# A change to a kernel

A Trainium2 kernel in raw Bass. Each change is traced through the code before it is run; then its result is given, and at the end why.

## The inputs

From the reference program:

~~~python
D_MODEL = 2048
BATCH = 1
SEQ = 1024
DEPTH = 1
D_MIX = D_MODEL
D_CONV = D_MIX // 2
CONV_GROUPS = 8
CONV_WIDTH = 31
D_SSD = D_MIX - D_CONV
SSD_HEAD_DIM = 64
SSD_HEADS = D_SSD // SSD_HEAD_DIM
SSD_GROUPS = 2
SSD_STATE = 128
SSD_CONV_WIDTH = 4
SSD_CHUNK = 128
SSD_XBC = D_SSD + 2 * SSD_GROUPS * SSD_STATE
D_IN_TOTAL = 2 * D_CONV + D_SSD + SSD_XBC + SSD_HEADS
N_EXPERTS = 32
N_EXPERT_GROUPS = 8
EXPERTS_PER_GROUP = N_EXPERTS // N_EXPERT_GROUPS
TOP_K = 2
D_EXPERT = 512
MOE_BLOCK = 128
EPS = 1e-6
kernel_name = "hymba_conformer_ssd_grouped_moe_adaln"
_drawn_inputs = setup_inputs
def setup_inputs(seed: int = 0) -> dict:
    key = jax.random.key(seed)
    ks = jax.random.split(key, 26)
    f32 = jnp.float32
    n = lambda k, s, sc: jax.random.normal(k, s, f32) * sc
    gn = SSD_GROUPS * SSD_STATE
    dt0 = jnp.exp(jax.random.uniform(ks[13], (DEPTH, SSD_HEADS), f32)
                  * (np.log(0.1) - np.log(1e-3)) + np.log(1e-3))
    return {
        "x": n(ks[0], (BATCH, SEQ, D_MODEL), 1.0),
        "c": n(ks[1], (BATCH, D_MODEL), 1.0),
        "w_mod": n(ks[2], (DEPTH, D_MODEL, 6 * D_MODEL), 0.5 * D_MODEL ** -0.5),
        "b_mod": n(ks[3], (DEPTH, 6 * D_MODEL), 0.02),
        "norm1_w": 1.0 + n(ks[4], (DEPTH, D_MODEL), 0.02),
        "w_in": n(ks[5], (DEPTH, D_MODEL, D_IN_TOTAL), D_MODEL ** -0.5),
        "conv_dw_w": n(ks[6], (DEPTH, CONV_WIDTH, D_CONV), CONV_WIDTH ** -0.5),
        "conv_dw_b": n(ks[7], (DEPTH, D_CONV), 0.02),
        "conv_ln_w": 1.0 + n(ks[8], (DEPTH, D_CONV), 0.02),
        "conv_ln_b": n(ks[9], (DEPTH, D_CONV), 0.02),
        "ssd_conv_w": n(ks[10], (DEPTH, SSD_CONV_WIDTH, SSD_XBC), SSD_CONV_WIDTH ** -0.5),
        "ssd_conv_b": n(ks[11], (DEPTH, SSD_XBC), 0.02),
        "a_log": jnp.log(jax.random.uniform(ks[12], (DEPTH, SSD_HEADS), f32, 1.0, 16.0)),
        "dt_bias": dt0 + jnp.log(-jnp.expm1(-dt0)),
        "d_skip": 1.0 + n(ks[14], (DEPTH, SSD_HEADS), 0.02),
        "ssd_norm_w": 1.0 + n(ks[15], (DEPTH, D_SSD), 0.02),
        "w_out": n(ks[16], (DEPTH, D_MIX, D_MODEL), D_MIX ** -0.5),
        "norm2_w": 1.0 + n(ks[17], (DEPTH, D_MODEL), 0.02),
        "w_router": n(ks[18], (D_MODEL, N_EXPERTS), D_MODEL ** -0.5),
        "router_bias": n(ks[19], (N_EXPERTS,), 0.01),
        "w_gate": n(ks[20], (DEPTH, N_EXPERTS, D_MODEL, D_EXPERT), D_MODEL ** -0.5),
        "w_up": n(ks[21], (DEPTH, N_EXPERTS, D_MODEL, D_EXPERT), D_MODEL ** -0.5),
        "w_down": n(ks[22], (DEPTH, N_EXPERTS, D_EXPERT, D_MODEL), D_EXPERT ** -0.5),
        "final_norm_w": 1.0 + n(ks[23], (D_MODEL,), 0.02),
    }
def setup_inputs(seed=0):
    import zlib
    import numpy as np
    out = dict(_drawn_inputs(seed))
    spreads = {}
    factors = {'norm1_w': 3.723,
     'conv_dw_b': 13.842,
     'conv_ln_w': 21.635,
     'conv_ln_b': 23.286,
     'ssd_conv_b': 10.229,
     'd_skip': 51.264,
     'ssd_norm_w': 18.681,
     'final_norm_w': 8.13,
     'norm2_w': 4.422}
    for name, (base, spread) in spreads.items():
        noise = np.random.default_rng([zlib.crc32(name.encode()), seed]).standard_normal(out[name].shape)
        drawn = base * np.exp(spread * noise) if base else spread * noise
        out[name] = __import__('jax').numpy.asarray(drawn.astype(out[name].dtype))
    for name, factor in factors.items():
        out[name] = (out[name] * factor).astype(out[name].dtype)
    return out
~~~

## The kernel

This version passes the check below. Parts that the changes do not touch are left out, as marked.

~~~python
from contextlib import ExitStack
import numpy as np
import concourse.bass as bass
from concourse import mybir
F32 = mybir.dt.float32
U32 = mybir.dt.uint32
I32 = mybir.dt.int32
F32R = mybir.dt.float32r
ALU = mybir.AluOpType
ACT = mybir.ActivationFunctionType
X = mybir.AxisListType.X
ds = bass.ds
P = 128
D = 2048
KT = D // P
SEQ = 1024
TT = SEQ // P
DC = 1024
DS = 1024
CT = DC // P
TAPS = 31
STAPS = 4
# ... lines 23 to 34 left out
MAX_ITEMS = 2 * SEQ // BLK + E - 1
# ... lines 36 to 41 left out
    def __init__(self, eng, sem, base=0):
        self.eng, self.sem, self.base, self.n = eng, sem, base, 0
# ... lines 44 to 47 left out
def hybrid_layer(nc, x, c, w_mod, b_mod, norm1_w, w_in, conv_dw_w, conv_dw_b, conv_ln_w, conv_ln_b,
# ... lines 49 to 55 left out
    ycv_d = scratch("ycv_d", (CT, P, SEQ))
    zs_d = scratch("zs_d", (CT, P, SEQ))
    xbc_d = scratch("xbc_d", (XT, P, SEQ))
# ... lines 59 to 62 left out
    x1_d = scratch("x1_d", (SEQ, D))
    h2_d = scratch("h2_d", (SEQ, D))
    nitems_d = scratch("nitems_d", (1, 4 + E // 4), I32)
    top = ExitStack()
    sems = {}
    def sem(name):
        assert name not in sems
        sems[name] = nc.alloc_semaphore(name=name)
        return sems[name]
# ... lines 72 to 75 left out
    def sb(stack, name, shape, dt=F32):
        return stack.enter_context(nc.sbuf_tensor(name, shape, dt))
# ... lines 78 to 80 left out
        return row_of(v).broadcast_to((P, n))
    with top:
        ps = top.enter_context(nc.psum_tensor("ps", [P, 8 * 512], F32))
# ... lines 84 to 90 stand in the diff
        epsc = sb(top, "epsc", [P, 1])
        vecs_at = nc.sbuf_base
        vecs = sb(top, "vecs", [P, XT, NV])
        dtt = sb(top, "dtt", [P, TT, H])
        da = sb(top, "da", [P, TT, H])
        gw = sb(top, "gw", [P, TT, 2])
        ssqp = sb(top, "ssqp", [P, TT, 4])
        cact = sb(top, "cact", [P, KT])
        ph01 = ExitStack()
        h_at = nc.sbuf_base
        hT = sb(ph01, "hT", [P, KT, SEQ])
        hl = nc.alloc_sbuf_tensor_at("hl", [P, KT, SEQ], F32R, offset=h_at)
        sh1 = sb(ph01, "sh1", [P, KT])
        sc1 = sb(ph01, "sc1", [P, KT])
        NA, NB = CT, XT // 3
        EARLY, LATE, CHUNKS = 5, 6, 7
        MOD_COLS = (2 * D, 4 * D, 3 * D, 5 * D)
        with ExitStack() as st:
            hh_at = nc.sbuf_base
            hh = sb(st, "hh", [P, KT, SEQ], F32R)
            wraw_i = sb(st, "wraw_i", [P, 3, 8, P])
            wih = sb(st, "wih", [P, 3, 8, P], F32R)
            wil_at = nc.sbuf_base
            wil = sb(st, "wil", [P, 3, 8, P], F32R)
            slot_at = nc.sbuf_base
            wm2 = sb(st, "wm2", [P, 2, 1024])
            macc2 = sb(st, "macc2", [P, 1024])
            sg = sb(st, "sg", [P, SEQ])
            sq_at = nc.sbuf_base
            sq = sb(st, "sq", [P, SEQ])
            acc_at = nc.sbuf_base
            acc = sb(st, "acc", [P, SEQ])
# ... lines 123 to 131 stand in the diff
            ssq = sb(st, "ssq", [P, TT])
            std = sb(st, "std", [P, TT])
            rstd = sb(st, "rstd", [P, TT])
            dsk = sb(st, "dsk", [P, H])
            xin = nc.alloc_sbuf_tensor_at("xin", [P, TT, D], F32, offset=hh_at)
            wmA = nc.alloc_sbuf_tensor_at("wmA", [P, 4, 1024], F32, offset=slot_at)
            wmB = nc.alloc_sbuf_tensor_at("wmB", [P, 4, 1024], F32, offset=hh_at + 12 * SEQ * 4)
            wmC = nc.alloc_sbuf_tensor_at("wmC", [P, 1, 1024], F32, offset=u_at)
            wmD = nc.alloc_sbuf_tensor_at("wmD", [P, 3, 1024], F32, offset=wil_at)
            mrows = nc.alloc_sbuf_tensor_at("mrows", [P, 512], F32, offset=u_at + 4096)
            junk = nc.alloc_sbuf_tensor_at("junk", [P, D], mybir.dt.bfloat16, offset=sq_at)
            vrow = nc.alloc_sbuf_tensor_at("vrow", [V_D, XBC], F32, offset=acc_at)
            mrow = nc.alloc_sbuf_tensor_at("mrow", [3 * KT, P], F32, offset=acc_at + XBC * 4)
# ... lines 145 to 150 stand in the diff
            dtb = sb(st, "dtb", [P, H])
            acol = sb(st, "acol", [P, H])
            s_const = sem("const_ready")
            s_cl, s_ml3, s_vrow, s_vz = sem("c_loaded"), sem("mod_rows_loaded"), sem("vrow_loaded"), sem("vrow_zeroed")
            s_cact = sem("c_activated")
# ... lines 156 to 161 stand in the diff
            s_mcol, s_vtr, s_colv, s_mods = sem("mod_columns"), sem("vecs_transposed"), sem("mod_rows_read"), sem("mods_ready")
            dx = [dd[:, TT * H * n:TT * H * (n + 1)].rearrange("p (j h) -> p j h", h=H) for n in range(8)]
            s_da, s_cs0, s_csr, s_cse, s_cst, s_dcs = (sem("da_ready"), sem("cs_summed"), sem("cs_copied"), sem("cs_exp_ready"),
# ... lines 165 to 173 left out
            s_dtl, s_sig, s_u, s_z, s_conv = (sem("dt_inputs_loaded"), sem("g_sigmoid"), sem("u_ready"),
                                              sem("z_silu"), sem("conv_done"))
            s_mean, s_d, s_sq, s_var, s_sd, s_nrm = (sem("mean_done"), sem("centred"), sem("squared"),
                                                     sem("var_done"), sem("sd_done"), sem("normed"))
            s_y, s_zs, s_ys, s_ms = sem("conv_out"), sem("z_stored"), sem("y_stored"), sem("modp_stored")
# ... lines 179 to 220 left out
            def evacuate_x(eng, copy, j, done):
                for q in range(4):
                    eng.wait_ge(s_xtr, 4 * j + q + 1)
                    at = xt_bank(4 * j + q)
                    copy(hT[:, 4 * q:4 * q + 4, j * P:(j + 1) * P],
                         ps[:, at:at + 512].rearrange("p (a b) -> p a b", b=P)).then_inc(done, 1)
            ys_at = [h_at + 1152]
            def over(name, shape, dt=F32, size=4):
                t = nc.alloc_sbuf_tensor_at(name, shape, dt, offset=ys_at[0])
# ... lines 230 to 233 left out
            wraw_o = nc.alloc_sbuf_tensor_at("wraw_o", [P, 3, 512], F32, offset=wro_at)
# ... lines 235 to 255 left out
            assert ys_at[0] <= dd_at
# ... lines 257 to 398 left out
            def ssd_scalar(act):
                def copy_z(j):
# ... lines 401 to 403 left out
                    act.activation(zt[:, j % 2, :], ps[:, BANK_X:BANK_X + DS], ACT.Copy).then_inc(s_zc, 1)
                def copy_b(j):
# ... lines 406 to 408 left out
                    act.activation(btok[:, j % 2, :, :].rearrange("p g n -> p (g n)"),
                                   ps[:, BANK_C + 2 * P:BANK_C + 4 * P], ACT.Copy).then_inc(s_bt, 1)
                def decay(j, g):
# ... lines 412 to 415 left out
                    for h in range(8 * g, 8 * g + 8):
                        ins = act.activation(ee[:, j % 3, h, :], csb[:, j % 3, h, :], ACT.Relu, scale=-1.0,
# ... lines 418 to 421 left out
                    act.activation(e, e, ACT.Exp, scale=-1.0).then_inc(s_ee, 1)
                def squares(j):
# ... lines 424 to 429 left out
                    act.activation(ystd[:, j, :], yssq[:, j, :], ACT.Sqrt, bias=epsc[:], scale=1.0 / (4 * P)).then_inc(s_sd2, 1)
                def round_y(j, g):
                    act.wait_ge(s_ytr, 2 * j + g + 1)
                    act.activation(toks(0, g, j), tiles(ps[:, BANK_T:BANK_T + 512]), ACT.Copy).then_inc(s_hi, 1)
# ... lines 434 to 459 left out
            def ssd_vector(dve):
# ... lines 461 to 475 left out
                def lower(j, g):
                    dve.wait_ge(s_hi, 2 * j + g + 1)
                    dve.tensor_tensor(toks(1, g, j), tiles(ps[:, BANK_T:BANK_T + 512]), toks(0, g, j).bitcast(F32),
                                      ALU.subtract).then_inc(s_lo, 1)
# ... lines 480 to 523 left out
            with nc.Block() as block:
                @block.sync
                def _(sp):
                    for j in range(TT):
                        sp.dma_start(xin[:, j, :], x[j * P:(j + 1) * P, :]).then_inc(s_x[j], 16)
                    def first(k):
# ... lines 530 to 542 left out
                    for n in range(NPART * KT):
# ... lines 544 to 546 left out
                        if n in (9, 12, 15):
                            first((n - 9) // 3)
                        if n in (KT + 8, KT + 12, 2 * KT):
                            first(3 + (KT + 8, KT + 12, 2 * KT).index(n))
# ... lines 551 to 565 left out
                    ssd_sync(sp)
                @block.gpsimd
                def _(pool):
# ... lines 569 to 580 stand in the diff
                                       base=0, pattern=[[1, P]], channel_multiplier=-1).then_inc(s_const, 1)
                    pool.affine_select(out=tris[:], in_=tris[:], compare_op=ALU.is_gt, fill=0.0,
                                       base=0, pattern=[[1, P]], channel_multiplier=-1).then_inc(s_const, 1)
                    pool.wait_ge(s_mcol, NPART)
                    pool.memset(u[:, 0:TAPS - 1], 0.0).then_inc(s_pz, 1)
                    pool.memset(xpad[:, 0:STAPS - 1], 0.0).then_inc(s_pz, 1)
# ... lines 587 to 590 left out
                    for r in range(CHUNKS * KT):
# ... lines 592 to 594 left out
                        if r == EARLY * NA + 2:
                            pool.wait_ge(s_conv, NA)
# ... lines 597 to 612 left out
                def round_w(act, k, it):
# ... lines 614 to 616 left out
                    act.activation(wih[:, s, :, :], wraw_i[:, s, :, :], ACT.Copy).then_inc(s_wr, 1)
                def split_w(dve, k, it):
                    s = k % 3
                    dve.wait_ge(s_wr, 6 * it + k + 1)
                    dve.tensor_tensor(wil[:, s, :, :], wraw_i[:, s, :, :], wih[:, s, :, :].bitcast(F32),
                                      ALU.subtract).then_inc(s_wsp[s], 1)
# ... lines 623 to 634 left out
                def first_proj(pe, r, t):
# ... lines 636 to 641 left out
                                             x_[:, t, 512 * h:512 * h + 512],
                                             start=(t == 0 and n == 0), stop=(t == KT - 1 and n == 2))
                    if t % 8 == 7:
# ... lines 645 to 663 stand in the diff
                        if i == 0 and part == 1:
                            pe.wait_ge(s_zb, 2)
                        if i == 0 and part >= 2:
# ... lines 667 to 680 left out
                    for j in range(TT):
# ... lines 682 to 695 left out
                        if j == TT - 2:
# ... lines 697 to 699 left out
                                             vrow[:, ct * P:(ct + 1) * P], ident[0:V_D, 0:V_D])
                            pe.wait_ge(s_ml3, 48)
                            wait_xt_bank_free(pe, 4 * TT - 6)
                            pe.transpose(ps[:, xt_bank(4 * TT):xt_bank(4 * TT) + 3 * KT], mrow[:],
                                         ident[0:3 * KT, 0:3 * KT]).then_inc(s_vtr, 1)
                    pe.wait_ge(s_pick, 1)
                    mod_columns(0)
                    pe.wait_ge(s_xea, 4 * TT - 4 * len(EVAC_BY_VECTOR))
                    pe.wait_ge(s_xed, 4 * len(EVAC_BY_VECTOR))
                    for part in range(NPART):
                        units = [(r, t) for r in range(3) for t in range(PT * part, PT * part + PT)]
                        for i, (r, t) in enumerate(units):
                            first_proj(pe, r, t)
                            if part < NPART - 1 and i < KT // 2 and i % 2 == 1:
                                mod_pair(part + 1, i - 1)
# ... lines 715 to 733 stand in the diff
                        for h in range(2):
                            for t in range(KT):
# ... lines 736 to 740 left out
                    def dt_columns():
                        pe.wait_ge(s_dtc, 1)
                        for j in range(TT):
                            last = pe.transpose(ps[:, 3584 + j * H:3584 + (j + 1) * H], sq[0:H, j * P:(j + 1) * P], ident[0:H, 0:H])
                        last.then_inc(s_dtt, 1)
                    def da_sums():
# ... lines 747 to 749 left out
                        pe.matmul(ps[:, 3200:3328], ones[:], rhs, start=True, stop=True)
                        pe.matmul(ps[:, 3328:3456], rhs, tri[:], start=True, stop=True).then_inc(s_cs0, 1)
                    for n in range(3, XT):
# ... lines 753 to 756 left out
                        if n == 11:
                            da_sums()
# ... lines 759 to 768 stand in the diff
                def act_finish(act, n, tile):
                    act.wait_ge(s_nrm, n)
                    act.activation(sq[:], dd[:], ACT.Silu, scale=vecs[:, tile, V_LNW:V_LNW + 1].rearrange("p a b -> p (a b)"),
                                   bias=vecs[:, tile, V_LNB:V_LNB + 1].rearrange("p a b -> p (a b)")).then_inc(s_y, 1)
                    act.wait_ge(s_y, n)
                    act.dma_start(ycv_d[tile, :, :].rearrange("a p n -> (a p) n"), sq[:]).then_inc(s_ys, 16)
# ... lines 775 to 784 left out
                def act_pad(act, r, it):
                    tile_done(act, r, it + NA)
                    act.wait_ge(s_cb, 3 * it + r)
                    act.activation(xpad[:, STAPS - 1:], ps[:, 1024 * r:1024 * r + 1024], ACT.Copy).then_inc(s_pad, 1)
                def act_xbc(act, r, it):
# ... lines 790 to 792 left out
                    act.activation(sg[:], acc[:], ACT.Silu).then_inc(s_xo, 1)
# ... lines 794 to 796 left out
                def _(act):
                    act.dma_start(ccol[:], c.rearrange("a (p t) -> (a p) t", t=KT)).then_inc(s_cl, 16)
                    for n, src in enumerate((b_mod[0, 0:D], b_mod[0, D:2 * D], norm1_w[0])):
                        act.dma_start(mrow[n * KT:(n + 1) * KT, :], src.rearrange("(t p) -> t p", p=P)).then_inc(s_ml3, 16)
                    act.wait_ge(s_vz, 1)
                    rows = [(V_TAP, TAPS, DC, conv_dw_w[0]), (V_CB, 1, DC, conv_dw_b), (V_LNW, 1, DC, conv_ln_w),
                            (V_LNB, 1, DC, conv_ln_b), (V_STAP, STAPS, XBC, ssd_conv_w[0]), (V_SB, 1, XBC, ssd_conv_b),
                            (V_SNW, 1, DS, ssd_norm_w)]
                    for r, n, w, src in rows:
                        act.dma_start(vrow[r:r + n, 0:w], src).then_inc(s_vrow, 16)
# ... lines 807 to 813 stand in the diff
                            if j > 0:
                                act.wait_ge(s_sqd, j)
                            act.activation(junk[:], xin[:, j, :], ACT.Square, accum_out=ssq[:, j:j + 1]).then_inc(s_sqd, 1)
                        act.wait_ge(s_sqd, 4 * g + 4)
                        act.activation(std[:, 4 * g:4 * g + 4], ssq[:, 4 * g:4 * g + 4], ACT.Sqrt, bias=epsc[:],
                                       scale=1.0 / D).then_inc(s_std, 1)
                    for j in range(TT):
                        if j not in EVAC_BY_VECTOR:
                            evacuate_x(act, lambda dst, src: act.activation(dst, src, ACT.Copy), j, s_xea)
                    for k in range(3):
                        round_w(act, k, 0)
                    def round_h(t):
                        act.wait_ge(s_mt, t + 1)
                        act.activation(hh[:, t, :], htmp[t % 3][:], ACT.Copy).then_inc(s_mh, 1)
# ... lines 828 to 834 left out
                    def conv_step(it, first=False, last=False):
                        n = it
                        round_w(act, 0, it + 1)
                        if not first:
                            act_square(act, n)
                        round_w(act, 1, it + 1)
                        if not first:
# ... lines 842 to 844 left out
                        if not first:
# ... lines 846 to 848 left out
                            act_pad(act, 0, 0)
                        else:
# ... lines 851 to 856 stand in the diff
                        conv_step(it)
# ... lines 858 to 864 stand in the diff
                    act.dma_start(wdt, wi_v[:, :, COL_DT:COL_DT + H], allow_slow_non_contiguous=True).then_inc(s_dtl, 16)
                    round_w(act, 2, NA + 1)
# ... lines 867 to 870 left out
                    act.activation(wdh[:], wdt, ACT.Copy).then_inc(s_wdr, 1)
# ... lines 872 to 876 left out
                    for i in range(1, NB):
# ... lines 878 to 881 left out
                        if i == 2:
                            act.wait_ge(s_dtp, 1)
                            act.activation(sq[0:H, :], ps[0:H, 3072:4096], ACT.Copy).then_inc(s_dtc, 1)
# ... lines 885 to 909 left out
                        else:
                            act.wait_ge(s_cb, XT)
                            act.activation(xc[:, 0, xbc_tile(XT - 1), :], acc[:, 0:P], ACT.Silu).then_inc(s_x6, 1)
                        act_xbc(act, 2, i)
                    ssd_scalar(act)
                def dve_centre(dve, n):
                    dve.wait_ge(s_mean, n)
# ... lines 917 to 922 stand in the diff
                    dve.tensor_tensor(dd[:], dd[:], sq[:], ALU.mult).then_inc(s_nrm, 1)
                def dve_gate(dve, order, it):
# ... lines 925 to 928 left out
                def dve_taps(dve, order, it, k0, k1):
                    for k in range(k0, k1):
                        if k == 0:
                            dve.wait_ge(s_u, it + 1)
                            order(dve.tensor_scalar(acc[:], u[:, 0:SEQ], vcur[:, V_TAP:V_TAP + 1], vcur[:, V_CB:V_CB + 1],
                                                    ALU.mult, ALU.add))
                            continue
                        ins = dve.scalar_tensor_tensor(out=acc[:], in0=u[:, k:k + SEQ], scalar=vcur[:, V_TAP + k:V_TAP + k + 1],
                                                       in1=acc[:], op0=ALU.mult, op1=ALU.add)
                        if k < TAPS - 1:
                            order(ins)
                        else:
                            ins.then_inc(s_conv, 1)
                            dve.wait_ge(s_conv, it + 1)
# ... lines 943 to 954 left out
                def dve_conv(dve, order, it, first=False):
                    dve_gate(dve, order, it)
                    split_w(dve, 0, it + 1)
                    if not first:
# ... lines 959 to 964 stand in the diff
                    dve_mod(dve, EARLY * it + 1)
                    dve_taps(dve, order, it, 9, 14)
                    dve_mod(dve, EARLY * it + 2)
                    dve_taps(dve, order, it, 14, 15)
                    if not first:
# ... lines 970 to 973 left out
                    dve_taps(dve, order, it, 19, 23)
                    split_w(dve, 3, it + 1)
# ... lines 976 to 981 stand in the diff
                    rows = list(late_rows(n))
                    if n == 0:
# ... lines 984 to 990 left out
                    order(dve.tensor_scalar(acc[:], xpad[:, 0:SEQ], vcur3[:, r, V_STAP:V_STAP + 1],
                                            vcur3[:, r, V_SB:V_SB + 1], ALU.mult, ALU.add))
                    for k in range(1, STAPS):
                        for row in rows[k - 1:k]:
                            dve_mod(dve, row)
                        ins = dve.scalar_tensor_tensor(out=acc[:], in0=xpad[:, k:k + SEQ],
                                                       scalar=vcur3[:, r, V_STAP + k:V_STAP + k + 1],
                                                       in1=acc[:], op0=ALU.mult, op1=ALU.add)
                        if k < STAPS - 1:
# ... lines 1000 to 1002 left out
                    for row in rows[STAPS - 1:]:
                        dve_mod(dve, row)
                @block.vector
                def _(dve):
# ... lines 1007 to 1026 left out
                            dve.wait_ge(s_hl, t - 2)
                        dve.tensor_scalar(htmp[t % 3][:], hT[:, t, :], sc1[:, t:t + 1], sh1[:, t:t + 1],
                                          ALU.mult, ALU.add).then_inc(s_mt, 1)
# ... lines 1030 to 1036 stand in the diff
                        rstd_x(g)
                        dve.wait_ge(s_rst, g + 1)
                        for j in range(4 * g, 4 * g + 4):
# ... lines 1040 to 1077 left out
                    dve_conv(dve, order, 0, first=True)
                    first = order.n
                    for it in range(1, NA):
                        order = Order(dve, o_p1, it * per_it - (per_it - first))
                        dve_conv(dve, order, it)
                        assert order.n == per_it
                    order = Order(dve, o_p1, first + (NA - 1) * per_it)
# ... lines 1085 to 1114 left out
                    def cs_copies():
# ... lines 1116 to 1121 left out
                        dve.tensor_tensor(dx[1], dx[0], dx[6], ALU.subtract).then_inc(s_dcs, 1)
# ... lines 1123 to 1131 left out
                    dve.tensor_tensor(wdl[:], wdt, wdh[:].bitcast(F32), ALU.subtract).then_inc(s_wds, 1)
# ... lines 1133 to 1160 left out
        rex = sb(top, "rex", [P, TT, E])
        biasr = sb(top, "biasr", [P, E])
        ph23 = ExitStack()
        assert nc.sbuf_base == ys_off
        sb(ph23, "ys_room", [P, 2, CT, SEQ])
        with ExitStack() as st:
            yc_at = nc.sbuf_base
            yc = sb(st, "yc", [P, 2, 2, TT // 2, CT, P], F32R)
            xa = sb(st, "xa", [P, TT // 2, D])
            g1row = sb(st, "g1row", [P, D])
            woh = sb(st, "woh", [P, 3, 512], F32R)
            wol = sb(st, "wol", [P, 3, 512], F32R)
            tmp = sb(st, "tmp", [P, 2, 512])
            mslot_at = nc.sbuf_base
            mslot = sb(st, "mslot", [P, 1024])
            gacc = sb(st, "gacc", [P, 512])
            assert nc.sbuf_base <= wro_at
            gslot_at = wro_at + 3 * 512 * 4
            gslot = nc.alloc_sbuf_tensor_at("gslot", [P, 2, 512], F32, offset=gslot_at)
            assert gslot_at + 2 * 512 * 4 <= 229368
            xb = nc.alloc_sbuf_tensor_at("xb", [P, TT // 2, D], F32, offset=ys_off)
            mod_in = nc.alloc_sbuf_tensor_at("mod_in", [P, 5, KT], F32, offset=mean_at)
            mod_scale = nc.alloc_sbuf_tensor_at("mod_scale", [P, 2, KT // 2], F32, offset=mean_at + 5 * KT * 4)
            mod_shift = nc.alloc_sbuf_tensor_at("mod_shift", [P, 2, KT // 2], F32, offset=mean_at + 6 * KT * 4)
            h2a = nc.alloc_sbuf_tensor_at("h2a", [P, D], F32, offset=yc_at + 8 * D)
            x1T = nc.alloc_sbuf_tensor_at("x1T", [P, D], F32, offset=yc_at + 12 * D)
            wr = nc.alloc_sbuf_tensor_at("wr", [P, KT, E], F32, offset=mslot_at)
            wrs = nc.alloc_sbuf_tensor_at("wrs", [P, KT, E], F32, offset=mslot_at + KT * E * 4)
            wrb = nc.alloc_sbuf_tensor_at("wrb", [P, KT, E], F32, offset=gslot_at)
            v_at = (vecs_at + 31) // 32 * 32
            sqj = nc.alloc_sbuf_tensor_at("sqj", [P, 512], mybir.dt.bfloat16, offset=v_at)
            lsb = nc.alloc_sbuf_tensor_at("lsb", [P, TT // 2, E], F32, offset=v_at + 1024)[:]
            lgt = nc.alloc_sbuf_tensor_at("lgt", [P, P], F32, offset=tri_at)
            lgl = nc.alloc_sbuf_tensor_at("lgl", [P, TT // 2, P], F32, offset=yc_at + 12 * D)
            fold = nc.alloc_sbuf_tensor_at("fold", [P, E], F32, offset=v_at + 1536)
# ... lines 1196 to 1271 left out
            def load(sp, o, m):
# ... lines 1273 to 1276 left out
                if m < 8:
                    half, t0 = k_tile(q, 0)
                    src = we_gu[kind][visit(o), half, :, t0:t0 + 4, :].rearrange("c t f -> c (t f)")
                    sp.dma_start(ring[:, s, :], src).then_inc(s_we[m], 16)
                else:
                    assert m % 2 == 0 and slot(o, m + 1) == s + 1
                    src = we_d[visit(o), (m - 8) // 2, :, :, :].rearrange("c t n -> c (t n)")
                    sp.dma_start(ring[:, s:s + 2, :].rearrange("p t n -> p (t n)"), src).then_inc(s_we[m], 16)
            place_at = [0]
            def place(name, shape, dt=F32, at=None):
                if at is None:
                    at = place_at[0]
                    place_at[0] += (int(np.prod(shape[1:])) * 4 + 31) // 32 * 32
                return nc.alloc_sbuf_tensor_at(name, shape, dt, offset=ys_off + at)
# ... lines 1291 to 1307 left out
            tok = nc.alloc_sbuf_tensor_at("tok", [P, NI], U32, offset=tri_at)
            pix = nc.alloc_sbuf_tensor_at("pix", [P, 1], U32, offset=tri_at + 384)
            pssq = nc.alloc_sbuf_tensor_at("pssq", [P, 1], F32, offset=tri_at + 416)
            prst = nc.alloc_sbuf_tensor_at("prst", [P, 1], F32, offset=tri_at + 448)
            pace2 = nc.alloc_sbuf_tensor_at("pace2", [P, 1], F32, offset=tri_at + 480)
# ... lines 1313 to 1323 left out
            def t3(name, a, b=None):
                return place(name, [P, a] if b is None else [P, a, b])
# ... lines 1326 to 1329 left out
            wE, w8, thr = t3("wE", E), t3("w8", G), t3("thr", SEQ // BLK)
# ... lines 1331 to 1334 left out
            cmp16 = t3("cmp16", E, SEQ // BLK)
            first = t3("first", E)
# ... lines 1337 to 1377 left out
            with nc.Block() as block:
# ... lines 1379 to 1409 left out
                def logit_fold(pe, j):
# ... lines 1411 to 1416 left out
                    src = lgt[:] if j < HT else lgl[:, j - HT, :]
                    pe.matmul(ps[:, lcols(j):lcols(j) + E], src, fold[:], start=True, stop=True).then_inc(s_lg, 1)
# ... lines 1419 to 1464 left out
                def _(sp):
                    for g in range(PIECES):
# ... lines 1467 to 1472 left out
                        if g == HALF - 6:
                            sp.wait_ge(s_rst, 64)
                            for v, src in enumerate((modr_d[0, :], modr_d[1, :], b_mod[0, 4 * D:5 * D], b_mod[0, 3 * D:4 * D],
                                                     norm2_w[0])):
                                sp.dma_start(mcol[v * KT:(v + 1) * KT, :], src.rearrange("(t p) -> t p", p=P)).then_inc(s_mcl, 16)
                            sp.dma_start(wr[:], w_router.rearrange("(t p) e -> p t e", p=P)).then_inc(s_wr, 16)
                            for v, src in enumerate((modr_d[0, :], modr_d[1, :], b_mod[0, 4 * D:5 * D], b_mod[0, 3 * D:4 * D],
                                                     norm2_w[0])):
                                sp.dma_start(mod_in[:, v, :].rearrange("c (h t) -> c h t", h=2),
                                             src.rearrange("(h c t) -> c h t", h=2, t=KT // 2)).then_inc(s_mi, 16)
                        if g == HALF + 2:
                            sp.wait_ge(s_wou, HALF)
                            sp.wait_ge(s_gst, 32)
                            for h, src in enumerate((modp_d[CHUNKS - 1, :, :], modg_d[:, :])):
                                sp.dma_start(gp[:, 1024 * h:1024 * h + 1024], src).then_inc(s_gp, 16)
# ... lines 1488 to 1532 left out
                def _(pool):
# ... lines 1534 to 1570 left out
                    def gather(i, col):
                        pool.tensor_copy(tix[:], col).then_inc(s_tix, 1)
                        pool.wait_ge(s_tix, i + 1)
                        pool.tensor_tensor(pace[:], ones[:, 0:1], ones[:, 0:1], ALU.mult)
# ... lines 1575 to 1577 left out
                    def scatter(i):
# ... lines 1579 to 1581 left out
                        pool.tensor_tensor(pace[:], ones[:, 0:1], ones[:, 0:1], ALU.mult)
# ... lines 1583 to 1586 left out
                    x_rows = pool.value_load(nitems_d[0:1, 1:2], min_val=0, max_val=2 * SEQ - 1)
# ... lines 1588 to 1597 left out
                    x_tokens = pool.value_load(nitems_d[0:1, 2 + E // PACK:3 + E // PACK], min_val=0, max_val=SEQ - 1)
# ... lines 1599 to 1612 left out
                    pool.tensor_tensor(pace2[:], ones[:, 0:1], ones[:, 0:1], ALU.mult)
# ... lines 1614 to 1624 left out
                def _(pe):
                    for g in range(PIECES):
# ... lines 1627 to 1631 left out
                        for j in range(HT):
                            if i == 0 and g > 0:
                                pe.wait_ge(s_of, HT * (g // KT - 1) + j + 1)
                            hi, lo = y[:, half, 0, j, k % CT, :], y[:, half, 1, j, k % CT, :]
# ... lines 1636 to 1657 left out
                        if g == HALF + 7:
                            pe.wait_ge(s_wrs, 2)
                            pe.matmul(ps[:, 3584:4096], ones[:], flat(wrb[:]), start=True, stop=True).then_inc(s_cm, 1)
# ... lines 1661 to 1691 left out
                    pe.matmul(ps[:, 512:512 + TT * E], ones[:], rhs, start=True, stop=True).then_inc(s_pre, 1)
# ... lines 1693 to 1719 left out
                def _(act):
# ... lines 1721 to 1736 left out
                    def std(half):
                        act.wait_ge(s_sq2, half + 1)
                        act.activation(std2[:, HT * half:HT * half + HT], ssq2[:, HT * half:HT * half + HT], ACT.Sqrt,
                                       bias=epsc[:], scale=1.0 / D).then_inc(s_std2, 1)
                    def evacuate(j, q):
# ... lines 1742 to 1750 left out
                        act.activation(x1T_tile(j)[:, 512 * q:512 * q + 512], ps[:, tbank(g):tbank(g) + 512],
                                       ACT.Copy).then_inc(s_xe, 1)
                    def norm_tile(j):
# ... lines 1754 to 1758 left out
                        act.activation(h2_tile(j), x1_tile(j), ACT.Identity, scale=rst2[:, j:j + 1]).then_inc(s_h2, 1)
                    def exp_logits(half):
                        act.wait_ge(s_ls, half + 1)
                        act.activation(rex[:, HT * half:HT * half + HT, :], lsum, ACT.Exp, scale=-1.0).then_inc(s_rex, 1)
                    for g in range(PIECES):
# ... lines 1764 to 1766 left out
                        act.activation(woh[:, g % 3, :], wraw_o[:, g % 3, :], ACT.Copy).then_inc(s_wor, 1)
# ... lines 1768 to 1773 left out
                        for c in range(6):
# ... lines 1775 to 1780 left out
                            if c >= 2 and g == SUMS[c] + 4:
                                act.wait_ge(s_row, c + 1)
                                at = 2048 + 1024 * (c % 2)
                                act.activation(mslot[0:1, :], ps[0:1, at:at + 1024], ACT.Copy).then_inc(s_rc, 1)
# ... lines 1785 to 1803 left out
                        for j in range(HT):
                            if g == xt_piece(j) + 7:
# ... lines 1806 to 1808 left out
                                act.activation(lgt[:], ps[:, BANK_L:BANK_L + P], ACT.Copy).then_inc(s_lc, 1)
                        if g == HALF + 63:
                            act.wait_ge(s_ll, HT + 1)
                            act.activation(lgl[:].rearrange("p j m -> p (j m)"), ps[:, BANK_L:BANK_L + HT * P], ACT.Copy).then_inc(s_lc, 1)
# ... lines 1813 to 1829 left out
                    act.activation(g2row[:], ps[:, BANK_G2:BANK_G2 + HALF_ROW], ACT.Copy).then_inc(s_g2, 1)
# ... lines 1831 to 1842 left out
                    def std_last(j0, j1):
                        act.wait_ge(s_sq3, j1)
                        act.activation(rst3[:, j0:j1], ssq3[:, j0:j1], ACT.Sqrt, bias=epsc[:], scale=1.0 / D).then_inc(s_std3, 1)
# ... lines 1846 to 1860 left out
                    act.activation(prst[:], pssq[:], ACT.Sqrt, bias=epsc[:], scale=1.0 / D).then_inc(s_std3, 1)
                @block.vector
                def _(dve):
# ... lines 1864 to 1888 left out
                    def g2_row(r):
# ... lines 1890 to 1893 left out
                        src = gslot[:, r % 2, :]
# ... lines 1895 to 1956 left out
                    for g in range(PIECES):
                        b = g // KT - 1
                        dve.wait_ge(s_wor, g + 1)
                        dve.tensor_tensor(wol[:, g % 3, :], wraw_o[:, g % 3, :], woh[:, g % 3, :].bitcast(F32),
                                          ALU.subtract).then_inc(s_wos, 1)
# ... lines 1962 to 2199 left out
~~~

## The check

Each version is built for the chip and then run in the instruction-level simulator with its race detector on. The run must end, and the outputs must be finite and agree with the reference within bounds. A version can fail by a data race, a semaphore race, a deadlock, NaN or inf, wrong values, a read of memory that it has not written, or a refusal by the build. The simulator fills memory that was never written with NaN and refuses most reads of bytes that still belong to an earlier tile. The race detector takes semaphore waits and drains, with what follows from them, as order. Queue order serves between TensorE's matmuls and transposes, except in the row-tile case below; on another engine it does not order a compute instruction's write after an earlier compute instruction's read, whatever the distance. It also counts as data races, when nothing orders them, two engines on one PSUM bank and 32-partition quadrant, reads included; two matmuls from different row tiles of one tiling mode into one bank and quadrant; and two Pool instructions in which different Q7 cores both read or both write the same 16 partitions, the cores being counted from each operand's start partition. A wait on an engine's compute instruction covers its earlier compute instructions. Most reads of SBUF or PSUM bytes last written under another tensor's name are refused, padding included.

## Change 1, to the kernel above

~~~diff
--- before.py
+++ after.py
@@ -84,7 +84,7 @@
         ident = sb(top, "ident", [P, P])
         ones = sb(top, "ones", [P, P])
         mean_at = nc.sbuf_base
-        mean = sb(top, "mean", [P, P])
+        sb(top, "mean", [P, P])
         tri_at = nc.sbuf_base
         tri = sb(top, "tri", [P, P])
         tris = sb(top, "tris", [P, P])
@@ -123,9 +123,13 @@
             dd_at = nc.sbuf_base
             sb(st, "dd_room", [P, SEQ])
             dd = nc.alloc_sbuf_tensor_at("dd", [P, SEQ], F32, offset=dd_at)
+            acc_lo = nc.alloc_sbuf_tensor_at("acc_lo", [P, SEQ], F32R, offset=dd_at)
+            sq_lo = nc.alloc_sbuf_tensor_at("sq_lo", [P, SEQ], F32R, offset=sq_at)
             u_at = nc.sbuf_base
             u = sb(st, "u", [P, TAPS - 1 + SEQ])
-            xpad = sb(st, "xpad", [P, STAPS - 1 + SEQ])
+            stat_at = (nc.sbuf_base + 31) // 32 * 32 + 32
+            xpad = sb(st, "xpad", [P, 8 + SEQ])[:, 9 - STAPS:]
+            stat_hi = nc.alloc_sbuf_tensor_at("stat_hi", [P, SEQ], F32R, offset=stat_at)
             colv = sb(st, "colv", [P, 3, KT])
             pick = sb(st, "pick", [P, 2])
             ccol = sb(st, "ccol", [P, KT])
@@ -145,6 +149,7 @@
             htmp = (acc, dd, sq)
             vcur = sb(st, "vcur", [P, NV])
             vcur3 = sb(st, "vcur3", [P, 3, NV])
+            meanr = nc.alloc_sbuf_tensor_at("meanr", [P, P], F32R, offset=mean_at)
             wdh = nc.alloc_sbuf_tensor_at("wdh", [P, KT, H], F32R, offset=sq_at)
             wdl = nc.alloc_sbuf_tensor_at("wdl", [P, KT, H], F32R, offset=sq_at + KT * H * 4)
             wdt = dd[:, 5 * TT * H:5 * TT * H + KT * H].rearrange("p (t h) -> p t h", h=H)
@@ -156,6 +161,8 @@
             s_x = [sem(f"x_loaded{j}") for j in range(TT)]
             s_wm = [sem(f"wmod_loaded{q}") for q in range(12)]
             s_mv, s_mrow, s_zb, s_pick = sem("wmod_summed"), sem("mod_rows_copied"), sem("sum_banks_zeroed"), sem("pick_ready")
+            s_mr, s_ahi, s_alo, s_shi, s_slo = (sem("mean_rounded"), sem("conv_rounded"), sem("conv_low_ready"),
+                                                sem("squares_rounded"), sem("squares_low_ready"))
             s_std, s_sqd, s_xn, s_xtr, s_rst = (sem("x_std"), sem("x_squared"), sem("x_normed"),
                                                 sem("x_transposed"), sem("x_rstd"))
             s_xea, s_xed = sem("x_evacuated_by_scalar"), sem("x_evacuated_by_vector")
@@ -569,12 +576,11 @@
                     pool.memset(vrow[:], 0.0).then_inc(s_vz, 1)
                     pool.memset(ident[:], 0.0).then_inc(s_const, 1)
                     pool.memset(ones[:], 1.0).then_inc(s_const, 1)
-                    pool.memset(mean[:], 1.0 / P).then_inc(s_const, 1)
                     pool.memset(tri[:], 1.0).then_inc(s_const, 1)
                     pool.memset(tris[:], 1.0).then_inc(s_const, 1)
                     pool.memset(epsc[:], EPS).then_inc(s_const, 1)
                     pool.memset(vecs[:], 0.0).then_inc(s_const, 1)
-                    pool.wait_ge(s_const, 7)
+                    pool.wait_ge(s_const, 6)
                     pool.affine_select(out=ident[:], in_=ident[:], compare_op=ALU.not_equal, fill=1.0,
                                        base=0, pattern=[[-1, P]], channel_multiplier=1).then_inc(s_const, 1)
                     pool.affine_select(out=tri[:], in_=tri[:], compare_op=ALU.is_ge, fill=0.0,
@@ -645,19 +651,33 @@
                         last.then_inc(s_wu[r], 1)
                 def stat(pe, src, done):
                     for h in range(2):
-                        last = pe.matmul(ps[:, 3072 + 512 * h:3584 + 512 * h], mean[:], src[:, 512 * h:512 * h + 512],
+                        last = pe.matmul(ps[:, 3072 + 512 * h:3584 + 512 * h], meanr[:].bitcast(F32), src[:, 512 * h:512 * h + 512],
                                          start=True, stop=True)
                     last.then_inc(done, 1)
-                def pe_mean(pe, n):
-                    pe.wait_ge(s_conv, n)
+                def stat2(pe, hi, lo, done):
+                    for h in range(2):
+                        for src in (hi, lo):
+                            last = pe.matmul(ps[:, 3072 + 512 * h:3584 + 512 * h], meanr[:], src[:, 512 * h:512 * h + 512],
+                                             start=(src is hi), stop=(src is lo))
+                    last.then_inc(done, 1)
+                def pe_mean(pe, n, split):
                     pe.wait_ge(s_sd, n - 1)
-                    stat(pe, acc, s_mean)
-                def pe_var(pe, n):
-                    pe.wait_ge(s_sq, n)
-                    stat(pe, sq, s_var)
+                    if split:
+                        pe.wait_ge(s_alo, n)
+                        stat2(pe, stat_hi, acc_lo, s_mean)
+                    else:
+                        pe.wait_ge(s_conv, n)
+                        stat(pe, acc, s_mean)
+                def pe_var(pe, n, split):
+                    if split:
+                        pe.wait_ge(s_slo, n)
+                        stat2(pe, stat_hi, sq_lo, s_var)
+                    else:
+                        pe.wait_ge(s_sq, n)
+                        stat(pe, sq, s_var)
                 @block.tensor
                 def _(pe):
-                    pe.wait_ge(s_const, 10)
+                    pe.wait_ge(s_const, 9)
                     def mod_pair(part, i):
                         for n in (KT * part + 2 * i, KT * part + 2 * i + 1):
                             pe.wait_ge(s_wm[WM_SLOTS[n]], 16 * wm_turn(n) + 16)
@@ -715,19 +735,20 @@
                                 mod_pair(part + 1, i)
                             if part < NPART - 1 and i == KT // 2 + 1:
                                 mod_columns(part + 1)
-                    def three(it):
+                    def three(it, split):
                         pe.wait_ge(s_sig, it)
                         proj(pe, 0, it)
                         pe.wait_ge(s_u, it)
                         proj(pe, 1, it)
-                        pe_mean(pe, it)
+                        pe_mean(pe, it, split)
                         pe.wait_ge(s_z, it)
                         proj(pe, 2, it, halves=(0,))
-                        pe_var(pe, it)
+                        pe_var(pe, it, split)
                         proj(pe, 2, it, halves=(1,))
+                    pe.wait_ge(s_mr, 1)
                     with pe.Fori(1, NA) as it:
-                        three(it)
-                    three(NA)
+                        three(it, True)
+                    three(NA, False)
                     def dt_proj():
                         pe.wait_ge(s_wds, 1)
                         pe.wait_ge(s_sd, NA)
@@ -759,10 +780,17 @@
                         pe.wait_ge(s_pad, n - 2)
                         proj(pe, n % 3, n // 3 + NA)
                     ssd_tensor(pe)
-                def act_square(act, n):
+                def act_square(act, n, split=True):
                     act.wait_ge(s_d, n)
                     act.wait_ge(s_ys, 16 * (n - 1))
                     act.activation(sq[:], dd[:], ACT.Square).then_inc(s_sq, 1)
+                    if split:
+                        act.wait_ge(s_sq, n)
+                        act.activation(stat_hi[:], sq[:], ACT.Copy).then_inc(s_shi, 1)
+                def act_round_conv(act, n):
+                    act.wait_ge(s_conv, n)
+                    act.wait_ge(s_var, n - 1)
+                    act.activation(stat_hi[:], acc[:], ACT.Copy).then_inc(s_ahi, 1)
                 def act_sd(act, n):
                     act.wait_ge(s_var, n)
                     act.activation(sq[:], ps[:, 3072:4096], ACT.Sqrt, bias=epsc[:]).then_inc(s_sd, 1)
@@ -807,7 +835,7 @@
                     act.dma_start(dsk[:], bcast(d_skip, H)).then_inc(s_vrow, 16)
                     act.wait_ge(s_cl, 16)
                     act.activation(cact[:], ccol[:], ACT.Silu).then_inc(s_cact, 1)
-                    act.wait_ge(s_const, 10)
+                    act.wait_ge(s_const, 9)
                     for g in range(2):
                         for j in range(4 * g, 4 * g + 4):
                             act.wait_ge(s_x[j], 16)
@@ -851,6 +879,10 @@
                             act_gates(act, it + 1)
                         round_w(act, 4, it + 1)
                         round_w(act, 5, it + 1)
+                        if not last:
+                            act_round_conv(act, it + 1)
+                    act.wait_ge(s_const, 9)
+                    act.activation(meanr[:], ones[:], ACT.Copy, scale=1.0 / P).then_inc(s_mr, 1)
                     act_gates(act, 0)
                     conv_step(0, first=True)
                     with act.Fori(1, NA - 1) as it:
@@ -858,7 +890,7 @@
                     conv_step(NA - 1, last=True)
                     act.wait_ge(s_zs, 16 * NA)
                     round_w(act, 0, NA + 1)
-                    act_square(act, NA)
+                    act_square(act, NA, split=False)
                     round_w(act, 1, NA + 1)
                     act_sd(act, NA)
                     act_finish(act, NA, ds(NA - 1, 1))
@@ -917,6 +949,9 @@
                     dve.wait_ge(s_y, n - 1)
                     dve.tensor_tensor(dd[:], acc[:], ps[:, 3072:4096], ALU.subtract).then_inc(s_d, 1)
                     dve.wait_ge(s_d, n)
+                def dve_low(dve, src, lo, n, rounded, done):
+                    dve.wait_ge(rounded, n)
+                    dve.tensor_tensor(lo[:], src[:], stat_hi[:].bitcast(F32), ALU.subtract).then_inc(done, 1)
                 def dve_norm(dve, order, n):
                     dve.wait_ge(s_sd, n)
                     order(dve.reciprocal(sq[:], sq[:]))
@@ -959,6 +994,8 @@
                         dve_centre(dve, it)
                     dve_taps(dve, order, it, 0, 4)
                     dve_mod(dve, EARLY * it)
+                    if not first:
+                        dve_low(dve, sq, sq_lo, it, s_shi, s_slo)
                     dve_taps(dve, order, it, 4, 7)
                     split_w(dve, 1, it + 1)
                     dve_taps(dve, order, it, 7, 9)
@@ -976,6 +1013,9 @@
                     dve_mod(dve, EARLY * it + 4)
                     dve_taps(dve, order, it, 23, TAPS)
                     split_w(dve, 4, it + 1)
+                    if it + 1 < NA:
+                        dve.wait_ge(s_y, it)
+                        dve_low(dve, acc, acc_lo, it + 1, s_ahi, s_alo)
                     split_w(dve, 5, it + 1)
                 def dve_xbc(dve, order, r, it):
                     n = 3 * it + r
@@ -1030,7 +1070,7 @@
                     def split_h(t):
                         dve.wait_ge(s_mh, t + 1)
                         dve.tensor_tensor(hl[:, t, :], htmp[t % 3][:], hh[:, t, :].bitcast(F32), ALU.subtract).then_inc(s_hl, 1)
-                    dve.wait_ge(s_const, 10)
+                    dve.wait_ge(s_const, 9)
                     dve.tensor_tensor(pick[:], ident[:, 0:64:32], ident[:, 64:128:32], ALU.add).then_inc(s_pick, 1)
                     dve.memset(ps[:, sum_bank(0):sum_bank(0) + PW], 0.0).then_inc(s_zb, 1)
                     def scale_x(g):
~~~

### Trace

1. Hunks in order.
- `mean` becomes a [P, P] room at `mean_at`, no longer bound to a variable.
- `acc_lo` is laid on `dd_at`, `sq_lo` on `sq_at`, `stat_hi` on `stat_at` inside `xpad`; `xpad` becomes a slice of a [P, 1032] tensor.
- `meanr` (F32R) is placed at `mean_at`. Five semaphores are added: `s_mr, s_ahi, s_alo, s_shi, s_slo`.
- Pool loses one memset; its wait goes from 7 to 6, and the PE, ACT and DVE waits from 10 to 9.
- PE: `stat` uses `meanr` bitcast; `stat2` runs hi and lo into banks 6 and 7; `three` takes `split`; a wait on `s_mr` is added.
- ACT: a rounding copy in `act_square`, new `act_round_conv`, the `meanr` write, `split=False` for tile NA.
- DVE: `dve_low` is called twice per iteration, one call behind a wait on `s_y`.

2. Constants count. Remaining memsets are ident, ones, tri, tris, epsc, vecs: 6. Three `affine_select` increments give 9. Pool waits for 6 and the three printed consumers for 9, so every threshold is reached and still covers all the selects.

3. `meanr`. Who writes it before PE reads? `act.activation(meanr[:], ones[:], ACT.Copy, scale=1.0 / P).then_inc(s_mr, 1)` follows `wait_ge(s_const, 9)`, and PE waits `s_mr` 1 before its loop. The value 2^-7 is exact in any rounding. The fp32 path for tile 8 reads it through `.bitcast(F32)`, under the same name. The later `mod_in` on those bytes belongs to the next block.

4. Geometry of `xpad`. The old size is 1027*4 = 4108 bytes, which pads to 4128; the new size is 1032*4 = 4128. With 32-byte placement nothing behind it moves. The view starts at element 5 (9 - 4) and is 1027 wide; pads are elements 5 to 7 and data elements 8 to 1031. `stat_at` is the rounded base plus 32 bytes, element 8, and 4096 bytes end exactly at 4128. So Pool's memset of `xpad[:, 0:3]` and `stat_hi` share no byte. The rounding in `stat_at` and in `v_at` is consistent with 32-byte placement.

5. Does `mrows` at `u_at + 4096` (2048 bytes) collide with the first `stat_hi` write? It reaches into `xpad`. The first `stat_hi` write waits `s_conv` 1, which needs the projection of tile 0. PE issues the last `mod_columns` during part NPART-2, before the last `first_proj` group, and the Trainium skill's TensorE page says matmuls complete in program order. The `mrows` reads are therefore over.

6. Counts across engines. ACT rounds conv for it = 0..6, so n = 1..7; split squares come from `conv_step(1..7)`, so n = 1..7. DVE does `acc_lo` for it+1 = 1..7 and `sq_lo` for it = 1..7. PE splits for it = 1..7 and runs n = 8 in fp32 on `s_conv` and `s_sq`. All four agree.

7. `stat_hi` is written twice per n. Round n waits `s_var` n-1; PE var n-1 waited `s_slo` n-1, so both PE and DVE readers are done. The square copy n follows `s_d` n, from centre, which waited `s_mean` n; that mean waited `s_alo` n. Both readers of the conv half are covered. A middle trip n = 4 has round 4 behind var 3, and copy 4 behind mean 4.

8. `acc_lo` over `dd`. At it = 0 the wait is `s_y` 0, so do early `htmp` users remain? ACT's `round_h` reads were waited by DVE through `s_mh`; DVE's own `split_h` reads precede the increment of `s_conv` 1, which DVE waits for, and that covers earlier DVE work. At it = 3, `s_y` 3 means `act_finish` 3 has read `dd`. Centre n overwrites `dd` only after `s_mean` n, when PE has consumed `acc_lo`; it writes under the name `dd` before ACT squares it. `acc` itself has ACT's read closed by `s_ahi` and DVE's low read closed by the `s_d` wait before tap 0 rewrites it.

9. `sq_lo` on `sq` is subtract in place. Output and first input start at one address, element for element; a two-tensor op has no two-port mode by the Trainium skill's VectorE page, so there is no split-half hazard. DVE waits `s_shi` n, so ACT's copy has read `sq`, whose last writer is `sq`. `act_sd` rewrites `sq` after `s_var` n, after PE has read `sq_lo`; that chain passes `s_shi`, so ACT's own earlier read is ordered too. `dve_norm` then reads bytes written as `sq`.

10. PSUM banks 6 and 7. Mean n waits `s_sd` n-1; var n's chain `s_slo`, `s_shi`, `s_sq`, `s_d` passes centre's read. `stat2` has start on hi and stop on lo, per bank, with no interleaved group. F32R pairs match on both operands.

11. Deadlock at the first trip. ACT in `conv_step(0)` rounds weights 0 to 5, then waits `s_conv` 1 and `s_var` 0. DVE reaches `s_conv` 1 with splits 0 to 3 and runs split 4, all fed by earlier ACT rounds, then waits `s_ahi` 1. Then `s_alo` 1 frees PE mean 1. Could `act_gates(it + 1)`, ahead of the rounding, need projection 2 of that tile? Weights 4 and 5 of it are rounded only after that line, so the passing order already rules it out.

12. Middle trip it = 4. DVE centre 4, taps 0 to 3, then waits `s_shi` 4. ACT reaches it after round 0 and `s_d` 4, with no later DVE step needed. `s_slo` 4 frees var 4, then `act_sd`, norm, `act_finish` 4 and `s_y` 4; all precede the DVE wait on `s_y` 4 and ACT's wait on `s_var` 4. No cycle.

13. Last trip. `conv_step(7)` skips the rounding and issues `act_pad(act, 0, 0)`, which rewrites `xpad` over `stat_hi`. Its `tile_done` for tile 8 needs `proj(pe, 0, 8)`, after var 7 on PE, so the last `stat_hi` readers are done. The write covers all 1024 data elements under the parent `xpad`, and the pads hold Pool's zeros, so the taps read no foreign name.

14. Numerics. hi plus the rounded residue reproduces fp32 closely, as the weight splitting does; variance is still of centred data. Hidden lines could hold another use of `mean` or `s_const`, but none is printed.

15. No step leaves a fault. The riskiest access is `stat_hi` inside `xpad`, closed by `act.wait_ge(s_var, n - 1)` and, at the end, by `tile_done` in `act_pad`. The forecast is a pass, with slight doubt over left-out lines.

Verdict before the run: it passes the check (chance of passing: 85 in 100).

### Result

The version passed the check. It also gave the right result on a Trainium2 chip.

## Why change 1 passed

A near version deadlocked:

~~~text
DeadlockException: Deadlock detected!
simulate(): machine quiescent with 26 timeline(s) still parked — deadlock:
  core 0 I-143: parked on SemWait { wait: SyncWait { sync_type: semaphore, id: 126, ant_name: Some("wmod_summed"), wait_mode: sem_ge_imm, wait_value: Some(9), wait_reg: None }, receive_overhead_ns: 0 }
  core 0 I-3708: parked on SemWait { wait: SyncWait { sync_type: semaphore, id: 162, ant_name: Some("h_modulated"), wait_mode: sem_ge_imm, wait_value: Some(1), wait_reg: None }, receive_overhead_ns: 8 }
[cut]
~~~

From that version to this one:

~~~diff
--- before.py
+++ after.py
@@ -724,5 +724,4 @@
                                          ident[0:3 * KT, 0:3 * KT]).then_inc(s_vtr, 1)
                     pe.wait_ge(s_pick, 1)
-                    pe.wait_ge(s_mr, 1)
                     mod_columns(0)
                     pe.wait_ge(s_xea, 4 * TT - 4 * len(EVAC_BY_VECTOR))
@@ -747,4 +746,5 @@
                         pe_var(pe, it, split)
                         proj(pe, 2, it, halves=(1,))
+                    pe.wait_ge(s_mr, 1)
                     with pe.Fori(1, NA) as it:
                         three(it, True)
~~~

The easiest place to break was where the tensor queue waits for the rounded constant. `s_mr` is raised by `act.activation(meanr[:], ones[:], ACT.Copy, scale=1.0 / P).then_inc(s_mr, 1)`, printed late on the scalar queue, after the definition of `round_h`, which holds `act.wait_ge(s_mt, t + 1)`; its calls are left out. For t = 0 that threshold is 1.

The vector engine raises `s_mt` when it writes `htmp` from `sc1` and `sh1`, which, by the names `mod_columns` and `mods_ready`, come from the modulation columns that `mod_columns(0)` starts on the tensor engine; the lines that write them are left out.

The near version had `pe.wait_ge(s_mr, 1)` directly before `mod_columns(0)`. The tensor engine then waited for the scalar engine, and the scalar engine for the tensor engine. The message's `h_modulated` at 1 is likely that scalar wait; `wmod_summed` at 9 is likely a weight-slot wait downstream. The diff prints `s_mv` as "wmod_summed", but the wait on it for 9, the definition of "h_modulated" and the calls of `round_h` are left out.

In this version the wait stands after the first projections, just before `pe.Fori(1, NA)`. `meanr` is first read in `pe_mean`, so the order is still kept. The scalar engine writes `meanr` before `act_gates(act, 0)` and so needs nothing from that loop. The deciding rule comes from the code: a wait must not precede, on its queue, work that its own increment depends on. The near run confirms the deadlock.

The trace in hindsight. The forecast was right. Step 3 came nearest: it notes that "PE waits `s_mr` 1 before its loop", but uses this only to order the write before the read. It does not ask what the scalar queue must pass before raising `s_mr`. Step 11 tests deadlock from `conv_step(0)` on, after that point, so the start-up cycle was left unexamined.

Steps 4, 6, 7, 9 and 10 do close the overlays, counts and banks. The printed definitions support the 4128 bytes and n = 1..7.

Step 13 rests on left-out lines: the branch around `act_pad(act, 0, 0)` and the body of `tile_done`. Step 11 also leans on unseen parts of `act_gates`. The result settles these doubts for the checked run, and the chip result was right as well.

To carry over. When a change adds a semaphore whose producer sits late on one queue, follow everything that queue must pass before the increment, and check that the consumer's wait comes after the work on its own queue that feeds that path.
